# A change to a kernel

A Trainium2 kernel in Tile. Each change is traced through the code before it is run; then its result is given, and at the end why.

## The reference

~~~python
import jax, jax.numpy as jnp
from jax import lax
import numpy as np
D_MODEL = 1024
BATCH = 1
SEQ = 2048
DEPTH = 1
N_MIXERS = 2
N_MEM = 256
MIX_WIDTH = D_MODEL
MEM_HEADS = 4
MEM_WIDTH = MIX_WIDTH // 4
MEM_HEAD_DIM = MEM_WIDTH // MEM_HEADS
MAIN_WIDTH = MIX_WIDTH - MEM_WIDTH
MLA_HEADS = 12
QK_NOPE = 64
QK_ROPE = 32
V_HEAD = MAIN_WIDTH // MLA_HEADS
Q_LORA = (3 * D_MODEL) // 8
KV_LORA = D_MODEL // 4
ROPE_THETA = 10000.0
Q_BLOCK = 128
FNET_GROUPS = 4
FNET_GROUP_DIM = MAIN_WIDTH // FNET_GROUPS
EPS = 1e-6
MLA_IN = Q_LORA + KV_LORA + QK_ROPE + MEM_WIDTH + MIX_WIDTH
FNET_IN = MAIN_WIDTH + MEM_WIDTH + MIX_WIDTH
kernel_name = "hybrid_mla_fnet_memory_encoder"
def rmsnorm(x, g):
    xf = x.astype(jnp.float32)
    y = xf * lax.rsqrt(jnp.mean(xf * xf, axis=-1, keepdims=True) + EPS)
    return (y * g.astype(jnp.float32)).astype(x.dtype)
def rope_tables(positions):
    inv_freq = 1.0 / (ROPE_THETA ** (jnp.arange(0, QK_ROPE, 2, dtype=jnp.float32) / QK_ROPE))
    ang = positions.astype(jnp.float32)[..., None] * inv_freq
    return jnp.cos(ang), jnp.sin(ang)
def apply_rope(t, cos, sin):
    tf = t.astype(jnp.float32)
    t1, t2 = tf[..., : QK_ROPE // 2], tf[..., QK_ROPE // 2:]
    return jnp.concatenate([t1 * cos - t2 * sin, t2 * cos + t1 * sin], axis=-1).astype(t.dtype)
def mla_attention(q_nope, q_rope, k_nope, k_rope, v):
    B, S, H, _ = q_nope.shape
    nb = S // Q_BLOCK
    scale = 1.0 / float(np.sqrt(QK_NOPE + QK_ROPE))
    def to_blocks(t):
        return jnp.moveaxis(t.reshape((B, nb, Q_BLOCK) + t.shape[2:]), 1, 0)
    def one_block(args):
        qn, qr = args
        s = (jnp.einsum('bqhd,bkhd->bhqk', qn, k_nope)
             + jnp.einsum('bqhr,bkr->bhqk', qr, k_rope)).astype(jnp.float32) * scale
        p = jax.nn.softmax(s, axis=-1).astype(v.dtype)
        return jnp.einsum('bhqk,bkhd->bqhd', p, v)
    out = lax.map(one_block, (to_blocks(q_nope), to_blocks(q_rope)))
    return jnp.moveaxis(out, 0, 1).reshape(B, S, H * V_HEAD)
def memory_cross_attention(q_mem, mem, mem_norm_g, w_mem_kv):
    B, S, _ = q_mem.shape
    q = q_mem.reshape(B, S, MEM_HEADS, MEM_HEAD_DIM)
    kv = (rmsnorm(mem, mem_norm_g) @ w_mem_kv).reshape(B, mem.shape[1], 2, MEM_HEADS, MEM_HEAD_DIM)
    k, v = kv[:, :, 0], kv[:, :, 1]
    s = jnp.einsum('bshd,bmhd->bhsm', q, k).astype(jnp.float32) * (1.0 / float(np.sqrt(MEM_HEAD_DIM)))
    p = jax.nn.softmax(s, axis=-1).astype(v.dtype)
    return jnp.einsum('bhsm,bmhd->bshd', p, v).reshape(B, S, MEM_WIDTH)
def mla_layer(x, mem, cos, sin, norm_g, w_in, q_norm_g, kv_norm_g, w_uq, w_ukv,
              mem_norm_g, w_mem_kv, w_out):
    B, S, _ = x.shape
    h = rmsnorm(x, norm_g)
    proj = h @ w_in
    o1 = Q_LORA
    o2 = o1 + KV_LORA
    o3 = o2 + QK_ROPE
    o4 = o3 + MEM_WIDTH
    c_q, c_kv, k_rope = proj[..., :o1], proj[..., o1:o2], proj[..., o2:o3]
    q_mem, gate = proj[..., o3:o4], proj[..., o4:]
    q = (rmsnorm(c_q, q_norm_g) @ w_uq).reshape(B, S, MLA_HEADS, QK_NOPE + QK_ROPE)
    kv = (rmsnorm(c_kv, kv_norm_g) @ w_ukv).reshape(B, S, MLA_HEADS, QK_NOPE + V_HEAD)
    q_nope = q[..., :QK_NOPE]
    q_rope = apply_rope(q[..., QK_NOPE:], cos[:, :, None, :], sin[:, :, None, :])
    k_nope, v = kv[..., :QK_NOPE], kv[..., QK_NOPE:]
    k_rope = apply_rope(k_rope, cos, sin)
    attn = mla_attention(q_nope, q_rope, k_nope, k_rope, v)
    mem_out = memory_cross_attention(q_mem, mem, mem_norm_g, w_mem_kv)
    branch = jnp.concatenate([attn, mem_out], axis=-1) * jax.nn.silu(gate)
    return x + branch @ w_out
def fnet_layer(x, mem, norm_g, w_in, w_fnet, mem_norm_g, w_mem_kv, w_out):
    B, S, _ = x.shape
    h = rmsnorm(x, norm_g)
    proj = h @ w_in
    f = proj[..., :MAIN_WIDTH].reshape(B, S, FNET_GROUPS, FNET_GROUP_DIM).astype(jnp.float32)
    q_mem = proj[..., MAIN_WIDTH:MAIN_WIDTH + MEM_WIDTH]
    gate = proj[..., MAIN_WIDTH + MEM_WIDTH:]
    spec = jnp.fft.fft2(f, axes=(1, 3), norm='ortho').real
    mixed = jnp.einsum('bsgc,gcd->bsgd', spec, w_fnet.astype(jnp.float32))
    mixed = mixed.reshape(B, S, MAIN_WIDTH).astype(x.dtype)
    mem_out = memory_cross_attention(q_mem, mem, mem_norm_g, w_mem_kv)
    branch = jnp.concatenate([mixed, mem_out], axis=-1) * jax.nn.silu(gate)
    return x + branch @ w_out
def setup_inputs(seed: int = 0) -> dict:
    key = jax.random.key(seed)
    ks = jax.random.split(key, 24)
    f32 = jnp.float32
    def w(k, shape, fan_in):
        return jax.random.normal(k, shape, f32) * (fan_in ** -0.5)
    def gain(k, n):
        return 1.0 + 0.02 * jax.random.normal(k, (n,), f32)
    x = jax.random.normal(ks[0], (BATCH, SEQ, D_MODEL), f32)
    mem = jax.random.normal(ks[1], (BATCH, N_MEM, D_MODEL), f32)
    offsets = jax.random.randint(ks[2], (BATCH, 1), 0, 1024, dtype=jnp.int32)
    positions = (jnp.arange(SEQ, dtype=jnp.int32)[None, :] + offsets).astype(jnp.int32)
    return {
        "x": x,
        "mem": mem,
        "positions": positions,
        "norm_g_l0": gain(ks[3], D_MODEL),
        "w_in_l0": w(ks[4], (D_MODEL, MLA_IN), D_MODEL),
        "q_norm_g_l0": gain(ks[5], Q_LORA),
        "kv_norm_g_l0": gain(ks[6], KV_LORA),
        "w_uq_l0": w(ks[7], (Q_LORA, MLA_HEADS * (QK_NOPE + QK_ROPE)), Q_LORA),
        "w_ukv_l0": w(ks[8], (KV_LORA, MLA_HEADS * (QK_NOPE + V_HEAD)), KV_LORA),
        "mem_norm_g_l0": gain(ks[9], D_MODEL),
        "w_mem_kv_l0": w(ks[10], (D_MODEL, 2 * MEM_WIDTH), D_MODEL),
        "w_out_l0": w(ks[11], (MIX_WIDTH, D_MODEL), MIX_WIDTH),
        "norm_g_l1": gain(ks[12], D_MODEL),
        "w_in_l1": w(ks[13], (D_MODEL, FNET_IN), D_MODEL),
        "w_fnet_l1": w(ks[14], (FNET_GROUPS, FNET_GROUP_DIM, FNET_GROUP_DIM), FNET_GROUP_DIM),
        "mem_norm_g_l1": gain(ks[15], D_MODEL),
        "w_mem_kv_l1": w(ks[16], (D_MODEL, 2 * MEM_WIDTH), D_MODEL),
        "w_out_l1": w(ks[17], (MIX_WIDTH, D_MODEL), MIX_WIDTH),
        "final_norm_g": gain(ks[18], D_MODEL),
    }
def reference(x, mem, positions,
              norm_g_l0, w_in_l0, q_norm_g_l0, kv_norm_g_l0, w_uq_l0, w_ukv_l0,
              mem_norm_g_l0, w_mem_kv_l0, w_out_l0,
              norm_g_l1, w_in_l1, w_fnet_l1, mem_norm_g_l1, w_mem_kv_l1, w_out_l1,
              final_norm_g):
    cos, sin = rope_tables(positions)
    for i in range(DEPTH):
        if i % N_MIXERS == 0:
            x = mla_layer(x, mem, cos, sin, norm_g_l0, w_in_l0, q_norm_g_l0, kv_norm_g_l0,
                          w_uq_l0, w_ukv_l0, mem_norm_g_l0, w_mem_kv_l0, w_out_l0)
        else:
            x = fnet_layer(x, mem, norm_g_l1, w_in_l1, w_fnet_l1,
                           mem_norm_g_l1, w_mem_kv_l1, w_out_l1)
    return rmsnorm(x, final_norm_g)
_drawn_inputs = setup_inputs
def setup_inputs(seed=0):
    import zlib
    import numpy as np
    out = dict(_drawn_inputs(seed))
    spreads = {}
    factors = {'norm_g_l0': 8.0,
     'q_norm_g_l0': 8.0,
     'kv_norm_g_l0': 8.0,
     'mem_norm_g_l0': 8.0,
     'final_norm_g': 2.903}
    for name, (base, spread) in spreads.items():
        noise = np.random.default_rng([zlib.crc32(name.encode()), seed]).standard_normal(out[name].shape)
        drawn = base * np.exp(spread * noise) if base else spread * noise
        out[name] = __import__('jax').numpy.asarray(drawn.astype(out[name].dtype))
    for name, factor in factors.items():
        out[name] = (out[name] * factor).astype(out[name].dtype)
    return out
~~~

## The kernel

This version passes the check below. Parts that the changes do not touch are left out, as marked.

~~~python
from contextlib import ExitStack
import concourse.bass as bass
import concourse.tile as tile
from concourse import mybir
from concourse.masks import make_identity
from concourse._compat import with_exitstack
F16 = mybir.dt.float16
F32 = mybir.dt.float32
BF16 = mybir.dt.bfloat16
I32 = mybir.dt.int32
AF = mybir.ActivationFunctionType
ALU = mybir.AluOpType
AX = mybir.AxisListType
PSUM = bass.MemoryType.PSUM
P = 128
SEQ = 2048
# ... lines 17 to 22 left out
NOPE = 64
ROPE = 32
QKD = NOPE + ROPE
VD = 64
# ... lines 27 to 31 left out
NA = QL + ROPE
NB = KVL + QMEM
NPT = NT // 2
GATE = 1024
EPS = 1e-6
CH = 512
NCH = SEQ // CH
TPC = CH // P
WS = 64.0
IWS = 1.0 / WS
# ... lines 42 to 54 stand in the diff
MROW = 64.0
INV_FREQ = [1.0, 0.5623413324356079, 0.3162277638912201, 0.17782793939113617,
            0.10000000149011612, 0.05623412877321243, 0.03162277862429619, 0.017782794311642647,
            0.009999999776482582, 0.005623413249850273, 0.003162277862429619, 0.0017782794311642647,
            0.0010000000474974513, 0.000562341301701963, 0.0003162277862429619, 0.00017782794020604342]
PI = 3.141592653589793
TWO_PI_PARTS = [6.28125, 0.0019354820251464844, -1.7484555314695172e-07]
MAGIC = 12582912.0
@with_exitstack
def kernel_body(ctx: ExitStack, tc: tile.TileContext, a, out: bass.AP):
# ... lines 65 to 69 left out
    sb = ctx.enter_context(tc.tile_pool(name="sb", bufs=1))
    ps = ctx.enter_context(tc.tile_pool(name="ps", bufs=1, space=PSUM))
    pin = [False]
    class Ordered:
        def __init__(self, eng):
            self.eng = eng
        def __getattr__(self, name):
            f = getattr(self.eng, name)
            def g(*args, **kw):
                ins = f(*args, **kw)
                if pin[0]:
                    tc.keep_in_program_order(ins)
                return ins
            return g
# ... lines 84 to 97 stand in the diff
        if strict[0]:
            tc.keep_in_program_order(ins)
        return ins
    def transpose(o, i):
        ins = nc.tensor.transpose(o, i, ident)
        if strict[0]:
            tc.keep_in_program_order(ins)
    def stt(o, i0, s, i1, op0, op1):
        vec.scalar_tensor_tensor(out=o, in0=i0, scalar=s, in1=i1, op0=op0, op1=op1)
    def tsc(o, i, s1, s2, op0, op1):
        vec.tensor_scalar(out=o, in0=i, scalar1=s1, scalar2=s2, op0=op0, op1=op1)
    def acopy(o, i, scale=1.0):
        act.activation(o, i, AF.Copy, scale=scale)
    def evac_hilo(hi, lo, p, scale=1.0):
        acopy(hi, p, scale)
        if scale == 1.0:
            vec.tensor_tensor(lo, p, hi, op=ALU.subtract)
        else:
            stt(lo, p, scale, hi, ALU.mult, ALU.subtract)
# ... lines 117 to 122 left out
    ident16 = sb.tile([P, P], F16, name="ident16")
    vec.tensor_copy(ident16, ident)
    mh = sb.tile([P, 4, QKD + 2], F16, name="mrow")
    gps.memset(mh, 0.0)
    def max_row(dim, mr, k):
        tsc(mh[:, :, dim], mr, 1.0 / MROW, k, ALU.mult, ALU.add)
        pr = PT("m")
        for n in range(4):
            mm(pr[0:dim + 1, n * P:(n + 1) * P], mh[:, n, 0:dim + 1], ident16, n == 0, n == 3)
# ... lines 132 to 134 left out
    cT = sb.tile([P, 10, SEQ], F16, name="cT")
# ... lines 136 to 139 left out
    def rsqrt(v, r, t):
# ... lines 141 to 143 left out
        else:
            vec.tensor_tensor(t, r, r, op=ALU.mult)
            vec.tensor_tensor(t, t, v, op=ALU.mult)
        tsc(t, t, -0.5, 1.5, ALU.mult, ALU.add)
        vec.tensor_tensor(r, r, t, op=ALU.mult)
    def rsqrt_on(eng, v, r, t):
        gps.tensor_tensor(r, v, mhalf[:, 0:v.shape[-1]], op=ALU.pow)
        eng.tensor_tensor(t, r, r, op=ALU.mult)
        eng.tensor_tensor(t, t, v, op=ALU.mult)
        eng.tensor_scalar(out=t, in0=t, scalar1=-0.5, scalar2=1.5, op0=ALU.mult, op1=ALU.add)
        eng.tensor_tensor(r, r, t, op=ALU.mult)
    def rms_rows(src, junk, n, scale=1.0):
        st = T("st", [P, 4], F32)
        act.activation(junk, src, AF.Square, scale=scale, accum_out=st[:, 0:1])
        tsc(st[:, 1:2], st[:, 0:1], 1.0 / n, EPS, ALU.mult, ALU.add)
        rsqrt(st[:, 1:2], st[:, 2:3], st[:, 3:4])
        return st[:, 2:3]
    def row_norm(xn):
        hT = T("B", [P, 2, NK, P], F16)
        r = rms_rows(xn, hT[:, 0].rearrange("p k t -> p (k t)").bitcast(BF16), DM)
        vec.tensor_scalar(out=xn, in0=xn, scalar1=r, scalar2=None, op0=ALU.mult)
        return hT
    def row_T(xn, hT, scale=1.0):
        for hf in range(2):
            pt = PT("m")
# ... lines 169 to 172 left out
            evac_hilo(hT[:, 0, hf * 4:hf * 4 + 4, :], hT[:, 1, hf * 4:hf * 4 + 4, :], p3, scale)
    def split_w(hi, lo, src, s=WS):
        acopy(hi, src, s)
        stt(lo, src, s, hi, ALU.mult, ALU.subtract)
    def rope(t1, t2, c, s, pa, pb, pc):
        gps.tensor_tensor(pa, t1, c, op=ALU.mult)
        gps.tensor_tensor(pb, t2, s, op=ALU.mult)
        gps.tensor_tensor(pc, t1, s, op=ALU.mult)
        gps.tensor_tensor(t1, pa, pb, op=ALU.subtract)
        gps.tensor_tensor(pa, t2, c, op=ALU.mult)
        gps.tensor_tensor(t2, pa, pc, op=ALU.add)
# ... lines 184 to 187 left out
    def load_xT(t, cs=slice(0, DM)):
        if t not in raws:
            raws[t] = T("B", [P, DM], F32)
        load(raws[t][:, cs], a["xT"][t][:, cs])
    def load_w1(k):
        W1r[k] = T("B", [P, NW1], F32)
# ... lines 194 to 204 left out
    vec.tensor_scalar(out=gcol, in0=gcol, scalar1=WS, scalar2=None, op0=ALU.mult)
    rt = sb.tile([P, NT, 3], F32, name="rt")
    def stats(t):
        xs = T("V", [P, DM], F32)
        load(xs, x[t * P:(t + 1) * P, :])
        st = T("st", [P, 4], F32)
        act.activation(xs, xs, AF.Square, accum_out=st[:, 0:1])
        eng = vec if t < DVE_TO else gps
        eng.tensor_scalar(out=st[:, 1:2], in0=st[:, 0:1], scalar1=1.0 / DM, scalar2=EPS, op0=ALU.mult, op1=ALU.add)
        rsqrt_on(eng, st[:, 1:2], st[:, 2:3], st[:, 3:4])
        eng.tensor_scalar(out=rt[:, t, 0:1], in0=st[:, 2:3], scalar1=XW, scalar2=None, op0=ALU.mult)
# ... lines 216 to 226 left out
        vec.tensor_scalar(out=kf, in0=kf, scalar1=-MAGIC, scalar2=None, op0=ALU.add)
# ... lines 228 to 237 left out
        eng.tensor_tensor(dst[1], src, dst[0], op=ALU.subtract)
# ... lines 239 to 243 left out
    def x_steps(i):
# ... lines 245 to 251 left out
        def first():
# ... lines 253 to 275 left out
    def prod_mm(ps_, i, an, wn, start, stop, blk, cols=None, js=range(4), fill=None):
# ... lines 277 to 292 left out
    A = {}
# ... lines 294 to 345 left out
    def a_tile(c, j):
        if (c, j) not in A:
            A[(c, j)] = T("B", [P, TPC, 256], F32)
        return A[(c, j)]
# ... lines 350 to 353 left out
    rows = {}
    krT = [None]
    krn = [None]
    def post_norm(t, p, n, o, g):
        eng = vec if t < DVE_TO else gps
        st = T("st", [P, 4], F32)
        junk = rows[t][:, NA + KVL:NA + KVL + QL // 2].bitcast(BF16)
        act.activation(junk[:, 0:n], p, AF.Square, scale=rt[:, t, 0:1], accum_out=st[:, 0:1])
        eng.tensor_scalar(out=st[:, 1:2], in0=st[:, 0:1], scalar1=1.0 / n, scalar2=EPS, op0=ALU.mult, op1=ALU.add)
        rsqrt_on(eng, st[:, 1:2], st[:, 2:3], st[:, 3:4])
        eng.tensor_scalar(out=st[:, 2:3], in0=st[:, 2:3], scalar1=rt[:, t, 0:1], scalar2=None, op0=ALU.mult)
# ... lines 365 to 377 left out
    def post_b(t):
# ... lines 379 to 392 left out
        jobs = [(cT[:, :, t * P:(t + 1) * P], n.rearrange("p j c -> p (j c)"))]
        if i == TPC - 1:
            c = t // TPC
            jobs += [(krT[hl][:, c * CH:(c + 1) * CH].rearrange("p (j c) -> p j c", j=TPC),
                      krn[0][:, hl].rearrange("p j c -> p (j c)")) for hl in range(2)]
        late.append((point[0] + 6, jobs))
    late = []
    def post_c():
        while late and late[0][0] <= point[0]:
            for o, i in late.pop(0)[1]:
# ... lines 403 to 407 left out
    def load_mem(m):
        memT[m] = T("B", [P, DM], F32)
# ... lines 410 to 416 left out
    def load_wmem(j):
        wf = T("V", [P, 2, 2 * QMEM], F32)
        load(wf, a["w_mem_kv_l0"][j * 256:(j + 1) * 256, :].rearrange("(k p) c -> p k c", p=P))
        wt = wms[j] = T("B", [P, 2, 2, 2 * QMEM], F16)
# ... lines 421 to 425 left out
    def mem_acc(h, q):
        if h == 0 and q == 0:
            kmem[0] = T("V", [P, 2, 2, 2, NMEM], F16)
            gps.memset(kmem[0][NOPE:NOPE + 1, :, :, 1, :], -MROW)
            vmem[0] = T("cn", [P, 2, MHEADS, 2 * VD + 1], F16)
            gps.memset(vmem[0][:, :, :, 2 * VD:2 * VD + 1], 1.0 / BS)
        if q == 0:
            wms["p"] = (PT("pv"), PT("pv"))
        pp = wms["p"]
        for k in range(q * 4, q * 4 + 4):
            for m in range(2):
                mT = memT[m]
                for i in range(2):
# ... lines 439 to 450 left out
                    for n, (l, r) in enumerate(terms):
                        mm(o, l, r, st and n == 0, k == NK - 1 and n == 2)
        if q == 1:
            for i in range(2):
# ... lines 455 to 460 left out
                else:
                    p3 = pp[i][:, 0:QMEM].rearrange("p (h d) -> p h d", h=MHEADS)
                    evac_hilo(vmem[0][:, i, :, VD:2 * VD], vmem[0][:, i, :, 0:VD], p3, IWS)
    class Group:
        pass
    def max_steps(g):
        steps = []
        nkb = max(1, g.nkeys // 512)
        w = min(512, g.nkeys)
        g.mcol = None
        def part(qt, kb):
            def f():
                if g.mcol is None:
                    g.mcol = T("st", [P, TPC, nkb], F32)
                pm = PT("m")
                mm(pm[:, 0:w], g.qhi[0:g.kd, qt * P:(qt + 1) * P], g.khi(kb * w, w), True, True)
                vec.tensor_reduce(g.mcol[:, qt, kb:kb + 1], pm[:, 0:w], axis=AX.X, op=ALU.max)
            return f
        def fin():
            mr = T("st", [P, TPC], F32)
            if nkb > 1:
                vec.tensor_reduce(mr, g.mcol, axis=AX.X, op=ALU.max)
            else:
                vec.tensor_copy(mr, g.mcol.rearrange("p a b -> p (a b)"))
            acopy(g.qhi[g.dim:g.dim + 1, :], max_row(g.dim, mr, -LN16 / (g.scale * MROW)))
        for qt in range(TPC):
            for kb in range(nkb):
                steps.append(part(qt, kb))
# ... lines 489 to 518 stand in the diff
        for qt in range(TPC):
            b = qt * PVW
            o = g.pv[:, b:b + PVW]
            hi, lo = phl[:, 0, qt * P:(qt + 1) * P], phl[:, 1, qt * P:(qt + 1) * P]
# ... lines 523 to 528 stand in the diff
        o3 = g.pv[:, 0:TPC * PVW].rearrange("p (q w) -> p q w", q=TPC)
        rc = T("st", [P, TPC, 1], F32)
# ... lines 531 to 553 stand in the diff
    def mem_steps(t):
        st = {}
        W = 2 * VD + 1
        def qm():
            q = st["q"] = T("W1", [P, MHEADS, 2, P], F16)
            pt = PT("m")
            for i in range(2):
                transpose(pt[:, i * P:(i + 1) * P], qrow(t)[:, i * P:(i + 1) * P])
            for j in range(2):
                src = pt[j * 64:(j + 1) * 64, 0:2 * P].rearrange("p (i t) -> p i t", i=2)
                acopy(q[0:NOPE, j::2, :, :], src.unsqueeze(2).to_broadcast([NOPE, 2, 2, P]))
                vec.tensor_tensor(q[NOPE:P, j::2, 0, :], src, q[0:NOPE, j::2, 0, :], op=ALU.subtract)
        def kt(h, n, o, w):
            return kmem[0][0:NOPE + 1 if n else P, h // 2, h % 2, n, o:o + w]
        def mx():
            mc = T("st", [P, MHEADS], F32)
            for i in range(2):
                pm = PT("m")
                for j in range(2):
                    h = 2 * i + j
                    mm(pm[:, j * NMEM:(j + 1) * NMEM], st["q"][:, h, 0, :], kt(h, 0, 0, NMEM), j == 0, True)
                vec.tensor_reduce(mc[:, 2 * i:2 * i + 2], pm.rearrange("p (j k) -> p j k", j=2),
                                        axis=AX.X, op=ALU.max)
            st["mc"] = mc
        def fin():
            pr = max_row(NOPE, st["mc"], -LN16 / (SC_MEM * MROW))
            acopy(st["q"][NOPE:NOPE + 1, :, 1, :], pr.rearrange("p (h t) -> p h t", h=MHEADS))
        def sc():
            q = st["q"]
            if not mtile:
                mtile.append(T("V", [P, 2, 2, CH], F16))
            for u in range(2):
                s = PT(mtag[0])
                for h in range(MHEADS):
                    o = s[:, h * P:(h + 1) * P]
                    mm(o, kt(h, 0, u * P, P), q[:, h, 0, :], h == 0, False)
                    mm(o, kt(h, 1, u * P, P), q[0:NOPE + 1, h, 1, :], False, True)
                ph = mtile[0][:, u]
                act.activation(ph[:, 0, :], s, AF.Exp, scale=SC_MEM)
                act.activation(s, s, AF.Exp, scale=SC_MEM)
                vec.tensor_tensor(ph[:, 1, :], s, ph[:, 0, :], op=ALU.subtract)
        def pvs():
            o = PT(mtag[0])
            for h in range(MHEADS):
                b = h * PVW
                for u in range(2):
                    hi, lo = [mtile[0][:, u, n, h * P:(h + 1) * P] for n in range(2)]
                    vl, vh = vmem[0][:, u, h, 0:VD], vmem[0][:, u, h, VD:W]
                    mm(o[:, b:b + PVW], hi, vh, u == 0 and h == 0, False)
                    mm(o[:, b:b + VD], hi, vl, False, False)
                    mm(o[:, b:b + PVW], lo, vh, False, u == 1)
            o3 = o[:, 0:MHEADS * PVW].rearrange("p (q w) -> p q w", q=MHEADS)
            rc = T("st", [P, MHEADS, 1], F32)
            vec.reciprocal(rc, o3[:, :, VD:PVW])
# ... lines 608 to 621 stand in the diff
    qst = []
    Wp = {}
    Ws = {}
    def load_wp(p):
        su = T("cn", [P, 3, 2 * QKD], F32)
        nc.sync.dma_start(su, a["wuq"][p].rearrange("(k p) c -> p k c", p=P))
        sk = T("cn", [P, 2, 2 * P], F32)
        nc.sync.dma_start(sk, a["wukv"][p].rearrange("(k p) c -> p k c", p=P))
        Ws[p] = (su, sk)
    def prep_w(p):
        if p not in Ws:
            load_wp(p)
        su, sk = Ws.pop(p)
        wu = T("W1", [P, 2, 3, 2 * QKD], F16)
        split_w(wu[:, 0], wu[:, 1], su)
        wk = T("W1", [P, 2, 2, 2 * P], F16)
        split_w(wk[:, 0], wk[:, 1], sk)
# ... lines 639 to 646 stand in the diff
        for hd in range(2):
            for new, old in zip(Kt[p][hd], krT):
                if new is not old:
                    nc.sync.dma_start(new[NOPE:QKD, :], old[NOPE:QKD, :])
        krT[:] = Kt[p][0]
    def alloc_v(p):
        Vt[p] = [T("V", [P, NT, 2 * VD + 1], F16) for _ in range(2)]
        for hd in range(2):
            gps.memset(Vt[p][hd][:, :, 2 * VD:2 * VD + 1], 1.0 / BS)
    def prep_k(p, c):
        wk = Wp[p][1]
        pk = PT("m")
        sl = slice(c * CH, (c + 1) * CH)
        for k in range(2):
            whi = wk[:, 0, k, 0:P]
            wlo = wk[:, 1, k, 0:P]
            mm(pk, wlo, ckvT[:, 0, k, sl], k == 0, False)
            mm(pk, whi, ckvT[:, 1, k, sl], False, False)
            mm(pk, whi, ckvT[:, 0, k, sl], False, k == 1)
        for hd in range(2):
            hi, lo = Kt[p][hd]
            evac_hilo(hi[0:NOPE, sl], lo[0:NOPE, sl], pk[hd * 64:(hd + 1) * 64, :], IWS)
    def prep_v(p, c):
        wk = Wp[p][1]
        pk = PT("m")
        for i in range(4):
            t = c * 4 + i
            ts_ = slice(t * P, (t + 1) * P)
            for k in range(2):
# ... lines 676 to 678 left out
                mm(o, ckvT[:, 1, k, ts_], vhi, k == 0 and i == 0, False)
                mm(o, ckvT[:, 0, k, ts_], vlo, False, False)
                mm(o, ckvT[:, 0, k, ts_], vhi, False, k == 1)
        p4 = pk.rearrange("p (i h d) -> p i h d", i=4, h=2)
        for hd in range(2):
            v = Vt[p][hd]
            evac_hilo(v[:, c * 4:c * 4 + 4, VD:2 * VD], v[:, c * 4:c * 4 + 4, 0:VD], p4[:, :, hd, :], IWS)
    def prep_q_steps(p, c):
        hold = {}
        sl = slice(c * CH, (c + 1) * CH)
        NP = 2 * NOPE
        RP = 2 * ROPE
        def rope_nat():
            wu = Wp[p][0]
            pq = PT("m")
            for i in range(TPC):
                ts_ = slice((c * TPC + i) * P, (c * TPC + i + 1) * P)
                o = pq[:, i * RP:(i + 1) * RP]
                for k in range(3):
                    mm(o, cqT[:, 1, k, ts_], wu[:, 0, k, NP:], k == 0 and i == 0, False)
                    mm(o, cqT[:, 0, k, ts_], wu[:, 1, k, NP:], False, False)
                    mm(o, cqT[:, 0, k, ts_], wu[:, 0, k, NP:], False, k == 2)
            W = TPC * RP
            qn = T("cn", [P, W + 3 * P], F32)
            acopy(qn[:, 0:W], pq[:, 0:W], IWS)
            q4 = qn[:, 0:W].rearrange("p (t h d) -> p t h d", t=TPC, h=2)
            pa, pb, pc = [qn[:, W + n * P:W + (n + 1) * P].rearrange("p (t h f) -> p t h f", t=TPC, h=2)
                          for n in range(3)]
            t0 = c * TPC
            cs = ctab[:, t0:t0 + TPC, :].unsqueeze(2).to_broadcast([P, TPC, 2, 16])
            sn = stab[:, t0:t0 + TPC, :].unsqueeze(2).to_broadcast([P, TPC, 2, 16])
            rope(q4[:, :, :, 0:16], q4[:, :, :, 16:32], cs, sn, pa, pb, pc)
            if not qst:
                qst.append(T("B", [P, 2, 2, TPC, P], F16))
# ... lines 713 to 715 left out
            hi, lo = [n[:, :, hl, :, NOPE:QKD] for hl in range(2)]
            acopy(hi, qh)
            gps.tensor_tensor(lo, qh, hi, op=ALU.subtract)
            for hd in range(2):
                qt = Qt[(p, hd, c)] = T("W1", [P, 2, CH], F16)
                nc.sync.dma_start(qt.rearrange("p a (i c) -> p (a i) c", i=TPC),
                                  n[:, hd].rearrange("p a i c -> p (a i c)"), transpose=True)
        def nope():
            wu = Wp[p][0]
            pq = PT("m")
            for k in range(3):
                mm(pq, wu[:, 1, k, 0:NP], cqT[:, 0, k, sl], k == 0, False)
                mm(pq, wu[:, 0, k, 0:NP], cqT[:, 1, k, sl], False, False)
                mm(pq, wu[:, 0, k, 0:NP], cqT[:, 0, k, sl], False, k == 2)
            for hd in range(2):
                qt = Qt[(p, hd, c)]
                evac_hilo(qt[0:NOPE, 0, :], qt[0:NOPE, 1, :], pq[hd * NOPE:(hd + 1) * NOPE, :], IWS)
        return [rope_nat, nope]
    def mla_group(p, hd, c):
        g = Group()
        g.kd = QKD
        g.c, g.col = c, (p * 2 + hd) * VD
        g.nkeys, g.dim, g.scale = SEQ, QKD, SC_MLA
        hi, lo = Kt[p][hd]
        g.khi = lambda o, n, e=0: hi[0:QKD + e, o:o + n]
        g.klo = lambda o, n: lo[0:QKD, o:o + n]
        qt = Qt[(p, hd, c)]
        g.qhi, g.qlo = qt[:, 0, :], qt[:, 1, :]
# ... lines 744 to 751 stand in the diff
    point = [0]
    def fill():
        point[0] += 1
        post_c()
        if hq and (hq[0][0] <= point[0] or not fq):
            hq.pop(0)[1]()
        elif fq:
            f = fq.pop(0)
            if f is not None:
                f()
    Wg = {}
    wgt, wgr, wgs = {}, {}, {}
    scr = {"b": dram.tile([P, 4, 3, 2, 512], F16, name="scr_b")}
    def wg_load(j):
        r = wgr[j] = [T("B", [P, GATE], F32) for _ in range(2)]
        for b in range(2):
            load(r[b], w_in[(j + 4 * b) * P:(j + 4 * b + 1) * P, NW1:NW1 + GATE])
    def wg_put(name, j, dst, src, eng):
        Wg[(name, j)] = hilo((dst[:, 0], dst[:, 1]), src, eng)
    def wg_base(j, n):
        g = gcol[:, j + 4 * (n > 0):j + 4 * (n > 0) + 1]
        d = T("W1", [P, 2, 512], F16)
        split_w(d[:, 0], d[:, 1], wgr[j][n > 0][:, (n // 2) * 512:(n // 2 + 1) * 512], g)
        nc.sync.dma_start(scr["b"][:, j, n], d)
    def wg_sum(j, n):
# ... lines 777 to 779 left out
        if n == 0:
            gps.tensor_tensor(b11, b12, b11, op=ALU.subtract)
            acopy(b22, b22, gg)
            stt(b12, b12, g, b22, ALU.mult, ALU.subtract)
        elif n == 1:
            stt(b22, b11, g, b22, ALU.mult, ALU.subtract)
            wgt[j] = T("B", [P, 2, 2, 512], F16)
            wg_put("T2", j, wgt[j][:, 0], b22, gps)
        elif n == 2:
            d = wgt[j][:, 1]
            acopy(d[:, 0], b11, g)
            stt(d[:, 1], b11, g, d[:, 0], ALU.mult, ALU.subtract)
            Wg[("T1", j)] = (d[:, 0], d[:, 1])
        elif n == 3:
            wgs[j] = T("B", [P, 2, 2, 512], F16)
            wg_put("T3", j, wgs[j][:, 0], b12, gps)
        else:
            stt(b21, b21, gg, b22, ALU.mult, ALU.add)
            wg_put("T4", j, wgs[j][:, 1], b21, vec)
            wgr.pop(j)
    def wg_reload():
        for j in range(4):
            d = T("B", [P, 2, 2, 512], F16)
            nc.sync.dma_start(d, scr["b"][:, j, 0:2])
            for n, b in enumerate(("B11", "B21")):
                Wg[(b, j)] = (d[:, n, 0], d[:, n, 1])
        for j in range(0, 4, 2):
            d = T("B", [P, 2, 2, 512], F16)
# ... lines 808 to 812 left out
    def silu(src, t, h):
        tmp = T("B", [P, 2, 512], F32)
        th, e = tmp[:, 0], tmp[:, 1]
        act.activation(th, src, AF.Tanh, scale=rt[:, t, 1:2])
        act.activation(e, src, AF.Relu, scale=rt[:, t, 2:3])
        act.activation(th, th, AF.Abs)
        act.activation(e, e, AF.Exp, scale=-1.0)
        stt(e, src, rt[:, t, 1:2], e, ALU.mult, ALU.mult)
        for q in range(2):
            qs = slice(q * 256, (q + 1) * 256)
            o = a_row(t, 2 * h + q)
            if 2 * h + q < 3:
                stt(o, th[:, qs], 1.0, e[:, qs], ALU.add, ALU.mult)
            else:
                stt(e[:, qs], th[:, qs], 1.0, e[:, qs], ALU.add, ALU.mult)
                gps.tensor_tensor(o, o, e[:, qs], op=ALU.mult)
    def add(o, i0, i1):
        vec.tensor_tensor(o, i0, i1, op=ALU.add)
    def gate_pair(i, after={}):
        t0, t1 = 2 * i, 2 * i + 1
        X, Y, Z = PT("sc"), PT("sc"), PT("sc")
        num = [0]
        def run(ps_, an, wn, st, sp):
            prod_mm(ps_, i, an, wn, st, sp, wg, fill=fill)
# ... lines 837 to 839 left out
        q1, u2, u3 = [T("cn", [P, 512], F32) for _ in range(3)]
        if i:
            run(X, "A11", "B11", True, False)
            acopy(q1, X)
            run(Y, "S2", "T2", True, False)
            add(u2, Y, q1)
            run(Z, "S1", "T1", True, False)
            run(Y, "S3", "T3", False, False)
            add(u3, Y, q1)
            add(u3, u3, Z)
        else:
# ... lines 851 to 855 left out
            add(u3, u3, Z)
            run(X, "A11", "B11", True, False)
            acopy(q1, X)
            add(u3, u3, q1)
            add(u2, u2, q1)
        silu(u3, t1, 1)
        run(X, "A12", "B21", False, True)
        silu(X, t0, 0)
        run(Y, "A22", "T4", False, True)
        add(q1, q1, Y)
        silu(q1, t1, 0)
        run(Z, "S4", "B22", False, True)
        add(u2, u2, Z)
        silu(u2, t0, 1)
# ... lines 870 to 886 stand in the diff
        tr = [lambda m=m: mem_T(m) for m in range(2)]
        acc = [lambda h=h, q=q: mem_acc(h, q) for h in range(2) for q in range(2)]
        for f in (n[0], w[0], None, n[1], w[1], None, w[2], tr[0], w[3], tr[1], None, *acc):
            fq.extend([f, None])
    MEM_OFF = (0, 3, 7, 11, 14)
    mwave = {}
    for t in range(NT):
        for n in range(5):
            mwave[5 * t + MEM_OFF[n]] = (t, n)
    mwave = [mwave.get(n) for n in range(5 * NT + 16)]
    mst = {}
    def mem_upto(t):
        while mwave and (mwave[0] is None or mwave[0][0] <= t):
            w = mwave.pop(0)
            if w is None:
                if t == NT - 1:
                    fq.append(None)
                continue
            u, n = w
            fq.append(lambda u=u, n=n: mst.setdefault(u, mem_steps(u) if u not in mst else None)[n]())
# ... lines 907 to 915 left out
    for j in range(4):
        wq.append(lambda j=j: wg_load(j))
        wq.extend([lambda j=j, n=n: wg_base(j, n) for n in range(3)])
        wq.extend([lambda j=j, n=n: wg_sum(j, n) for n in range(5)])
    side = {}
    def fill1a(p):
        point[0] += 1
        post_c()
        for f in side.pop(p, ()):
            f()
        if p in (0, 1, 2, 3, 5, 6, 7) and fq and side["t"] > 2:
            f = fq.pop(0)
            if f is not None:
                f()
        if p in WG_AT and wq and side["t"] > 4:
            wq.pop(0)()
    mem_prep()
    for t in range(NT):
        strict[0] = t > 1
        pp = pps.get(t)
        if pp is None:
            side = {"t": t}
            add_ = lambda p, f: side.setdefault(p, []).append(f)
# ... lines 939 to 958 left out
            pp = [PT("sc"), None]
            gemm1a(pp, t, 0)
            post_a0(t, pp[0])
            pp[1] = PT("sc")
# ... lines 963 to 975 left out
    hq.append((point[0] + 4, lambda: post_b(NT - 1)))
    mem_upto(NT - 1)
    fq[:] = [f for g in fq for f in (g, *[None] * FQN)]
    wg_reload()
    for i, c in ((1, 0.5), (2, -1.0)):
        vec.tensor_scalar(out=rt[:, :, i:i + 1], in0=rt[:, :, 0:1], scalar1=c, scalar2=None, op0=ALU.mult)
    x_load(1)
    for i in range(NPT):
# ... lines 984 to 999 left out
        if i + 1 < NPT:
            for n, f in zip(X_AT, x_steps(i + 1)):
                hooks.setdefault(n, []).append(f)
        if i + 2 < NPT:
            hooks.setdefault(X_AT[2], []).append(lambda: x_load(i + 2))
# ... lines 1005 to 1007 left out
    while hq or fq:
# ... lines 1009 to 1011 left out
    def branch_T(i):
# ... lines 1013 to 1015 left out
        eng = gps if early else vec
        (a11, a12), (a21, a22) = [[[a_row(2 * i + t, 2 * h + q) for q in range(2)] for h in range(2)] for t in range(2)]
        def comb(out, x0, x1, op):
            for q in range(2):
                eng.tensor_tensor(out[q], x0[q], x1[q], op=op)
            return out
        def put(name, src, eng):
            n = T("V", [P, 2, H], F16)
            for q, r in enumerate(src):
                hilo((n[:, 0, q * 256:(q + 1) * 256], n[:, 1, q * 256:(q + 1) * 256]), r, eng)
            d = T("B" if name in ("A11", "A12") and not early else "W1", [P, 8, P], F16)
# ... lines 1027 to 1029 left out
        return [
            lambda: put("A11", a11, eng),
            lambda: put("A22", a22, eng),
            lambda: put("S1", comb(a22, a21, a22, ALU.add), gps),
            lambda: put("S3", comb(a21, a11, a21, ALU.subtract), gps),
            lambda: put("S2", comb(a11, a22, a11, ALU.subtract), gps),
            lambda: put("A12", a12, eng),
            lambda: put("S4", comb(a12, a12, a11, ALU.subtract), gps),
        ]
    order = [(p, hd, c) for p in range(NPAIR) for c in range(NCH) for hd in range(2)]
    cur = first["g"]
    wo_in = a["w_out_l0"]
    wot = {}
    wo_scr = dram.tile([7, P, 4, 2, 512], F16, name="wo_scr")
# ... lines 1044 to 1046 left out
    def wo_load(i):
        j, n = i // 2, i % 2
        r = raw[i] = T("B", [P, 2, 2, 256], F32)
# ... lines 1050 to 1052 left out
    def wo_split(i, b0, names):
        j, n = i // 2, i % 2
        st = {}
        def hi(b):
            def f():
                if "s" not in st:
                    st["s"] = T("B", [P, 2, 2, 256], F16)
                pool(gps.tensor_copy(st["s"][:, 0, b], raw[i][:, b0, b]))
            return f
        def lo(b):
            def f():
                s = st["s"]
                pool(gps.tensor_tensor(s[:, 1, b], raw[i][:, b0, b], s[:, 0, b], op=ALU.subtract))
# ... lines 1066 to 1068 left out
    def wo_steps(i):
# ... lines 1070 to 1072 left out
        def diff(n):
# ... lines 1074 to 1076 left out
            pool(gps.tensor_tensor(o, x0, x1, op=ALU.subtract))
# ... lines 1078 to 1081 left out
    def wo_get(name):
        b = WO_BLK.index(name)
        if b < 2:
            w = [T("B", [P, 2, 2, 512], F16) for _ in range(2)]
            parts = [w[k // 2][:, k % 2] for k in range(4)]
        else:
            o = 2 + 2 * b if b < 4 else 2 * b - 8
            c4 = cT[:, o:o + 2].rearrange("p b (k h c) -> p (b k) h c", k=2, h=2)
            parts = [c4[:, k] for k in range(4)]
        for k in range(4):
            nc.sync.dma_start(parts[k], wo_scr[b, :, k])
        wot[name] = parts
    def wo(name, k, hl):
# ... lines 1095 to 1103 stand in the diff
    for n, f in enumerate(branch_T(0)):
        wo_at.setdefault(BR_AT[0] + (BR_AT[1] + n * BR_AT[2]) // 16, []).append(((BR_AT[1] + n * BR_AT[2]) % 16, f))
    def wo_slots(gi):
        return wo_at.get(gi, ())
    for gi, (p, hd, c) in enumerate(order):
        slots = [[] for _ in range(16)]
        j = gi % 8
        if hd == 0:
            np_, nc_ = (p, c + 1) if c < NCH - 1 else (p + 1, 0)
            if p == NPAIR - 1 and c:
                np_, nc_ = p, c + 2
        if hd == 0 or gi == len(order) - 7:
            if hd:
                np_, nc_ = p, 2
            if np_ < NPAIR and nc_ < NCH:
                st = prep_q_steps(np_, nc_)
                for u, s in zip((2,11), st):
                    slots[u].append(s)
        if p + 1 < NPAIR:
            if j == 0:
                slots[8].append(lambda p=p: prep_w(p + 1))
                slots[12].append(lambda p=p: (alloc_k(p + 1), alloc_v(p + 1)))
            if j in (1, 3):
                for n, u in ((0, 3), (1, 11)):
                    slots[u].append(lambda p=p, cc=(j // 2) * 2 + n: prep_k(p + 1, cc))
            if j in (5, 7):
                for n, u in ((0, 3), (1, 11)):
                    slots[u].append(lambda p=p, cc=((j - 4) // 2) * 2 + n: prep_v(p + 1, cc))
        for u, f in wo_slots(gi):
            slots[u].append(f)
        if gi + 1 < len(order):
            hold = {}
            def mk(n, key):
                def f():
                    if "g" not in hold:
                        hold["g"] = mla_group(*key)
                        hold["s"] = max_steps(hold["g"])
                    hold["s"][n]()
                return f
            for n in range(16):
                slots[(n * 13) // 16 if True else n].append(mk(n, order[gi + 1]))
            slots[14].append(mk(16, order[gi + 1]))
        for u in range(16):
            stream.unit(cur, u)
            if gi >= WO_FIRST and ucount[0] % 8 in (1, 4, 7) and wo_todo:
                wo_todo.pop(0)()
# ... lines 1150 to 1153 left out
    stream.flush()
    SC = IWS / BS
    chain = [None]
    def prod(ps_, i, an, wn, start, stop, cols=None):
        args = (ps_, i, an, wn, start, stop, wo, cols)
        if chain[0] is None or start:
# ... lines 1160 to 1165 left out
    L, R = slice(0, 512), slice(512, DM)
# ... lines 1167 to 1170 left out
    for i in range(NT // 2):
# ... lines 1172 to 1174 left out
        y0, y1 = T("B", [P, DM], F32), T("B", [P, DM], F32)
        nc.sync.dma_start(y0, x[t0 * P:(t0 + 1) * P, :])
        nc.sync.dma_start(y1, x[t1 * P:(t1 + 1) * P, :])
        e0, e1 = T("B", [P, DM], F32), T("B", [P, DM], F32)
        p1, u2, u3 = e0[:, L], e0[:, R], e1[:, L]
        X, Y, Z = PT("pv" if i else "sc"), PT("sc"), PT("sc")
        prod(X, i, "A11", "B11", True, False)
        acopy(p1, X, SC)
        gps.tensor_tensor(y1[:, L], y1[:, L], p1, op=ALU.add)
        prod(Y, i, "S2", "T2", True, False)
        stt(u2, Y, SC, p1, ALU.mult, ALU.add)
        gps.tensor_tensor(y0[:, R], y0[:, R], u2, op=ALU.add)
        prod(Z, i, "S1", "T1", True, last)
        stt(y1[:, R], Z, SC, y1[:, R], ALU.mult, ALU.add)
        if last:
            stt(y0[:, R], Z, SC, y0[:, R], ALU.mult, ALU.add)
        for an in ("S3", "A12") if last else ("A12", "S3"):
            if an == "A12":
                prod(X, i, "A12", "B21", False, True)
                stt(y0[:, L], X, SC, y0[:, L], ALU.mult, ALU.add)
# ... lines 1195 to 1200 stand in the diff
                gps.tensor_tensor(y1[:, R], y1[:, R], u3, op=ALU.add)
        if not last:
            prod(Z, i, "S4", "B22", False, True)
            stt(y0[:, R], Z, SC, y0[:, R], ALU.mult, ALU.add)
            finish(t0, y0, e0)
        prod(Y, i, "A22", "T4", False, True)
        stt(y1[:, L], Y, SC, y1[:, L], ALU.mult, ALU.add)
        if not last:
            finish(t1, y1, e1)
    i, t0, t1 = NT // 2 - 1, NT - 2, NT - 1
    yg = T("B", [P, DM], F32)
# ... lines 1212 to 1214 left out
    def rstd(n0, n1):
        st = T("st", [P, 4], F32)
        vec.tensor_reduce(st[:, 0:1], sq[:, n0:n1], axis=AX.X, op=ALU.add)
        tsc(st[:, 1:2], st[:, 0:1], 1.0 / DM, EPS, ALU.mult, ALU.add)
# ... lines 1219 to 1228 left out
    for n in range(2):
        cs = slice(n * 256, (n + 1) * 256)
        ys = slice(512 + n * 256, 512 + (n + 1) * 256)
        Z = PT("pv" if n else "sc")
        prod(Z, i, "S4", "B22", True, True, cs)
        stt(y0[:, ys], Z[:, cs], SC, y0[:, ys], ALU.mult, ALU.add)
        square(y0, e0, ys, n + 1)
        vec.tensor_tensor(yg[:, ys], y0[:, ys], gf[:, ys], op=ALU.mult)
    r0 = rstd(0, 3)
    vec.tensor_scalar(out=yg[:, L], in0=yg[:, L], scalar1=r0, scalar2=None, op0=ALU.mult)
# ... lines 1239 to 1242 left out
def kernel(**inputs):
# ... lines 1244 to 1249 left out
    def put(name, a):
        a = _np.ascontiguousarray(a)
        arrays[f"in_{name}_dram"] = a
        aps[name] = nc.dram_tensor(f"in_{name}_dram", a.shape, mybir.dt.from_np(a.dtype),
                                   kind="ExternalInput").ap()
# ... lines 1255 to 1258 left out
    put("w1", _np.concatenate([w[:, 0:QL], w[:, QL + KVL:QL + KVL + ROPE], w[:, QL:QL + KVL],
                               w[:, QL + KVL + ROPE:NW1]], axis=1))
    put("xT", x.reshape(NT, P, NK, P).transpose(0, 3, 2, 1).reshape(NT, P, DM))
    put("gcols", _np.concatenate([_np.asarray(inputs[n]).reshape(NK, P).T
                                  for n in ("norm_g_l0", "mem_norm_g_l0")], axis=1))
    wuq = _np.asarray(inputs["w_uq_l0"]).reshape(QL, NPAIR, 2, QKD)
    put("wuq", _np.concatenate([wuq[..., :NOPE].reshape(QL, NPAIR, 2 * NOPE),
                                wuq[..., NOPE:].reshape(QL, NPAIR, 2 * ROPE)], axis=2).transpose(1, 0, 2))
    put("wukv", _np.asarray(inputs["w_ukv_l0"]).reshape(KVL, NPAIR, 2, 2, VD).transpose(1, 0, 3, 2, 4)
        .reshape(NPAIR, KVL, 4 * VD))
    put("posT", _np.asarray(inputs["positions"])[0].reshape(NT, P).T)
    put("inv_freq", _np.array(INV_FREQ, dtype=_np.float32))
    out = nc.dram_tensor("out_0_dram", (1, SEQ, DM), F32, kind="ExternalOutput").ap()
# ... lines 1272 to 1275 left out
~~~

## The check

Each version is built for the chip and then run in the instruction-level simulator with its race detector on. The run must end, and the outputs must be finite and agree with the reference within bounds. A version can fail by a data race, a semaphore race, a deadlock, NaN or inf, wrong values, a read of memory that it has not written, or a refusal by the build. The simulator fills memory that was never written with NaN and refuses most reads of bytes that still belong to an earlier tile. Tile gives a tile its slot at its first write; tiles of one tag take their slots in the order in which the code first writes them, while other ready work may be reordered; a deadlock over slots is found when the kernel is built.

## Change 1, to the kernel above

~~~diff
--- before.py
+++ after.py
@@ -42,13 +42,16 @@
 XS = 16.0
 XW = 1.0 / (XS * WS)
 BS = 1.0 / 16.0
+LAG = 3
+LAG_ROWS = 9
+P_HALVES = {"n": 10, "f": 4, "t": 8}
+P_GPS = (0, 2, 4, 6)
 PVW = VD + 1
 X_PART = {0: ((0, slice(0, 256)),), 1: ((0, slice(256, 1024)),), 2: ((1, slice(0, 512)),), 3: ((1, slice(512, 1024)),)}
 X_JOIN = 2
 DVE_TO = 4
 WO_FIRST = 2
 BR_AT = (46, 2, 2)
-A_AT = (0, 8, 24, 41)
 LN16 = 2.772588722239781
 SC_MLA = 1.0 / float(96.0 ** 0.5)
 SC_MEM = 1.0 / 8.0
@@ -84,14 +87,14 @@
     vec, act, gps = Ordered(nc.vector), Ordered(nc.scalar), Ordered(nc.gpsimd)
     dram = ctx.enter_context(tc.tile_pool(name="dram", bufs=1, space=bass.MemoryType.DRAM))
     TAGS = {"B": 29, "V": 4, "W1": 9, "cn": 4, "st": 4, "sm": 2,
-            "sc": 3, "m": 3, "pv": 2}
+            "x": 8}
     cnt = [0]
     def T(tag, shape, dt):
         cnt[0] += 1
         return sb.tile(shape, dt, tag=tag, bufs=TAGS[tag], name=f"{tag}_{cnt[0]}")
     def PT(tag):
         cnt[0] += 1
-        return ps.tile([P, 512], F32, tag=tag, bufs=TAGS[tag], name=f"ps_{tag}_{cnt[0]}")
+        return ps.tile([P, 512], F32, tag="x", bufs=TAGS["x"], name=f"ps_{tag}_{cnt[0]}")
     strict = [False]
     def mm(o, lhsT, rhs, start, stop):
         ins = nc.tensor.matmul(o, lhsT, rhs, start=start, stop=stop, skip_group_check=True)
@@ -489,30 +492,30 @@
         steps.append(fin)
         return steps
     ucount = [0]
+    def split_p(phl, pf):
+        eng = gps if ucount[0] % 8 in P_GPS else vec
+        ucount[0] += 1
+        eng.tensor_tensor(phl[:, 1, :], pf, phl[:, 0, :], op=ALU.subtract)
     def scores(g, u):
-        s = PT(g.sctag)
+        s = PT("sc")
         kl = g.klo(u * P, P)
         kh = g.khi(u * P, P)
         kh1 = g.khi(u * P, P, g.dim + 1 - g.kd)
         mm(s, kl, g.qhi[0:g.kd, :], True, False)
         mm(s, kh, g.qlo[0:g.kd, :], False, False)
         mm(s, kh1, g.qhi[0:g.dim + 1, :], False, True)
-        phl, pf = g.alloc()
-        if pf is None:
-            pf = s
+        phl, pf = p_half("n"), p_half("f")
         cast = g.last and u % 2 == 0
         if not cast:
             act.activation(phl[:, 0, :], s, AF.Exp, scale=g.scale)
         act.activation(pf, s, AF.Exp, scale=g.scale)
         if cast:
             vec.tensor_copy(phl[:, 0, :], pf)
-        eng = gps if ucount[0] % 8 in (0, 3, 6) else vec
-        ucount[0] += 1
-        eng.tensor_tensor(phl[:, 1, :], pf, phl[:, 0, :], op=ALU.subtract)
+        split_p(phl, pf)
         g.p[u] = phl
     def pv(g, u):
         if u == 0:
-            g.pv = PT(g.pvtag)
+            g.pv = PT("pv")
         phl = g.p.pop(u)
         last = u == g.nkeys // P - 1
         vl, vh = g.v(u)
@@ -523,6 +526,43 @@
             mm(o, hi, vh, u == 0 and qt == 0, False)
             mm(g.pv[:, b:b + VD], hi, vl, False, False)
             mm(o, lo, vh, False, last)
+    def scores_rows(g, u):
+        qt, kb = divmod(u, NCH)
+        q = slice(qt * P, (qt + 1) * P)
+        s = PT("sc")
+        kl, kh = g.klo(kb * CH, CH), g.khi(kb * CH, CH)
+        mm(s, g.qhi[0:g.kd, q], kl, True, False)
+        mm(s, g.qlo[0:g.kd, q], kh, False, False)
+        mm(s, g.qhi[0:g.kd, q], kh, False, True)
+        if kb == 0:
+            g.banks, g.mcol = [], T("st", [P, NCH], F32)
+        vec.tensor_reduce(g.mcol[:, kb:kb + 1], s, axis=AX.X, op=ALU.max)
+        g.banks.append(s)
+        if kb < NCH - 1:
+            return
+        nb = T("st", [P, 2], F32)
+        vec.tensor_reduce(nb[:, 0:1], g.mcol, axis=AX.X, op=ALU.max)
+        tsc(nb[:, 1:2], nb[:, 0:1], -g.scale, LN16, ALU.mult, ALU.add)
+        for k, s in enumerate(g.banks):
+            stream.at(max(0, k - 1), lambda k=k, s=s: exp_rows(g, qt * NCH + k, s, nb[:, 1:2]))
+    def exp_rows(g, u, s, bias):
+        phl, pf, tr = p_half("n"), p_half("f"), p_half("t")
+        act.activation(phl[:, 0, :], s, AF.Exp, scale=g.scale, bias=bias)
+        act.activation(pf, s, AF.Exp, scale=g.scale, bias=bias)
+        split_p(phl, pf)
+        nc.sync.dma_start(tr, phl.rearrange("p a c -> p (a c)"), transpose=True)
+        g.p[u] = tr
+    def pv_rows(g, u):
+        if u == 0:
+            g.pv = PT("pv")
+        tr = g.p.pop(u)
+        qt, kb = divmod(u, NCH)
+        o = g.pv[:, qt * PVW:(qt + 1) * PVW]
+        for j in range(TPC):
+            vl, vh = g.v(kb * TPC + j)
+            mm(o, tr[:, j], vh, u == 0 and j == 0, False)
+            mm(o[:, 0:VD], tr[:, j], vl, False, False)
+            mm(o, tr[:, TPC + j], vh, False, kb == NCH - 1 and j == TPC - 1)
     def evac(g):
         at = a_tile(g.c, g.col // 256)
         gs = at[:, :, g.col % 256:g.col % 256 + VD]
@@ -531,23 +571,29 @@
         vec.reciprocal(rc, o3[:, :, VD:PVW])
         vec.tensor_tensor(gs, o3[:, :, 0:VD], gs, op=ALU.mult)
         gps.tensor_tensor(gs, gs, rc.to_broadcast([P, TPC, VD]), op=ALU.mult)
-    LAG = 3
     class Stream:
         def __init__(self):
-            self.pending = []
+            self.jobs = []
+            self.n = self.seq = 0
+        def at(self, lag, f):
+            self.seq += 1
+            self.jobs.append((self.n + 1 + lag, self.seq, f))
+            self.jobs.sort(key=lambda e: e[:2])
+        def step(self):
+            self.n += 1
+            while self.jobs and self.jobs[0][0] <= self.n:
+                self.jobs.pop(0)[2]()
         def unit(self, g, u):
-            scores(g, u)
-            self.pending.append((g, u))
-            if len(self.pending) > LAG:
-                self.pop()
-        def pop(self):
-            g, u = self.pending.pop(0)
-            pv(g, u)
+            (scores_rows if g.rows else scores)(g, u)
+            self.at(LAG_ROWS if g.rows else LAG, lambda: self.values(g, u))
+            self.step()
+        def values(self, g, u):
+            (pv_rows if g.rows else pv)(g, u)
             if u == g.nkeys // P - 1:
                 evac(g)
         def flush(self):
-            while self.pending:
-                self.pop()
+            while self.jobs:
+                self.step()
     stream = Stream()
     mtile = []
     mtag = ["pv"]
@@ -608,14 +654,20 @@
             vec.tensor_tensor(qrow(t).rearrange("p (q w) -> p q w", q=MHEADS), o3[:, :, 0:VD],
                               rc.to_broadcast([P, MHEADS, VD]), op=ALU.mult)
         return [qm, mx, fin, sc, pvs]
-    upool = []
-    uidx = [0]
-    def mla_alloc():
-        if not upool:
-            upool.extend(T("B", [P, 1024], F32) for _ in range(4))
-        tl = upool[uidx[0] % 4]
-        uidx[0] += 1
-        return tl[:, 0:512].bitcast(F16).rearrange("p (a b) -> p a b", a=2), tl[:, 512:1024]
+    halves = {}
+    hidx = {"n": 0, "f": 0, "t": 0}
+    def p_half(kind):
+        if kind not in halves:
+            h = halves[kind] = []
+            for _ in range(P_HALVES[kind] // 2):
+                if kind == "f":
+                    tl = T("B", [P, 2, CH], F32)
+                else:
+                    tl = T("B", [P, 2, 2, CH] if kind == "n" else [P, 2, 8, P], F16)
+                h.extend((tl[:, 0], tl[:, 1]))
+        n = hidx[kind]
+        hidx[kind] = n + 1
+        return halves[kind][n % P_HALVES[kind]]
     Kt = {}
     Vt = {}
     Qt = {}
@@ -639,8 +691,7 @@
         Wp[p] = (wu, wk)
     def alloc_k(p):
         Kt[p] = [[T("B", [P, SEQ], F16) for _ in range(2)] if p or hd else list(krT) for hd in range(2)]
-        for hd in range(2):
-            gps.memset(Kt[p][hd][0][QKD:QKD + 1, :], -MROW)
+        gps.memset(Kt[p][1][0][QKD:QKD + 1, :], -MROW)
         if p:
             copy_kr(p)
     def copy_kr(p):
@@ -744,8 +795,7 @@
         g.v = lambda u: (Vt[p][hd][:, u, 0:VD], Vt[p][hd][:, u, VD:2 * VD + 1])
         g.p = {}
         g.last = (p, hd, c) == (NPAIR - 1, 1, NCH - 1)
-        g.pvtag, g.sctag = "pv", "sc"
-        g.alloc = mla_alloc
+        g.rows = hd == 0
         return g
     krT[:] = [T("B", [P, SEQ], F16), T("B", [P, SEQ], F16)]
     fq, hq = [], []
@@ -870,17 +920,18 @@
     FQN = 2
     X_AT = (0, 1, 2)
     WG_AT = (1, 2, 3, 5, 7)
-    spill = dram.tile([NCH, 3, P, TPC, 256], F32, name="spill")
+    spill = dram.tile([NCH, 4, P, TPC, 256], F32, name="spill")
     def spill_A(c):
         for j in (1, 2, 3):
-            nc.sync.dma_start(spill[c, j - 1], A.pop((c, j)))
+            put_A(j, c)
+    def put_A(j, c):
+        nc.sync.dma_start(spill[c, j], A.pop((c, j)))
     def reload_A(j, c):
-        nc.sync.dma_start(a_tile(c, j), spill[c, j - 1])
+        nc.sync.dma_start(a_tile(c, j), spill[c, j])
     first = {}
     def first_max():
         gps.memset(mh, 0.0)
         first["g"] = mla_group(0, 0, 0)
-        fq.extend(max_steps(first["g"]))
     def mem_prep():
         w = [lambda j=j: load_wmem(j) for j in range(4)]
         n = [lambda m=m: mem_norm(m) for m in range(2)]
@@ -1095,9 +1146,12 @@
         return wot[name][k][:, hl]
     wo_at = {}
     wo_todo = [f for i in range(8) for f in wo_steps(i)]
-    for n in range(12):
-        c, j = n % NCH, 1 + n // NCH
-        wo_at.setdefault(A_AT[j] + c, []).append((0, lambda j=j, c=c: reload_A(j, c)))
+    for j, c in ((j, c) for j in range(2) for c in range(NCH)):
+        g = 16 * j + 2 * c
+        wo_at.setdefault(g + 11, []).append((0, lambda j=j, c=c: put_A(j, c)))
+        wo_at.setdefault(g + 15, []).append((1, lambda j=j, c=c: reload_A(j + 1, c)))
+    for n, j in enumerate((0, 1, 3)):
+        wo_at.setdefault(41 + n, []).append((0, lambda j=j: reload_A(j, 0)))
     for n, name in enumerate(WO_BLK):
         g = (41 if n < 4 else 46) + n % 2
         wo_at.setdefault(g, []).append((5, lambda name=name: wo_get(name)))
@@ -1195,6 +1249,9 @@
                 if not last:
                     for f in branch_T(i + 1):
                         f()
+                    if i % 2 == 0 and i < 6:
+                        for j in (0, 1, 3):
+                            reload_A(j, i // 2 + 1)
             else:
                 prod(Y, i, "S3", "T3", False, False)
                 stt(u3, Y, SC, p1, ALU.mult, ALU.add)
~~~

### Trace

1. The hunks in order.
- Constants: `LAG_ROWS`, `P_HALVES`, `P_GPS` are added and `A_AT` goes.
- `TAGS`: PSUM tags sc/m/pv (3+3+2) become one tag `x` with 8 banks.
- `scores`: always tag sc, takes `p_half` buffers and calls `split_p`.
- New `scores_rows`, `exp_rows`, `pv_rows`: score rows with queries on partitions, two more `st` tiles, and a transposing DMA into `t` halves.
- `Stream`: a timed job list replaces `pending`.
- `p_half` replaces `upool`: 5+2+4 `B` tiles instead of 4.
- `alloc_k`: the -MROW memset is kept for hd 1 only.
- `mla_group`: `g.rows = hd == 0`.
- `spill` grows to 4 blocks, with `put_A` and `reload_A`; `first_max` drops its max steps.
- `wo_at`: new put/reload times, plus reloads in the final loop.

2. PSUM, eight banks, one tag. Each old tag was satisfiable by itself in code order, so at most 3+3+2 = 8 tiles were live in the old phases. Row groups hold `g.banks`, four banks at kb = 3. Exponentials then run at lags 0, 0, 1, 2. With T the step of the kb = 3 unit, banks 0 and 1 end at T, bank 2 at T+1 and bank 3 at T+2, while new banks arrive at T+1 and T+2. That gives four live, one or two `pv` tiles, and one or two transient "m" tiles. Two `pv` tiles overlap only in units 3 to 8 of an hd 1 group, where the row banks are already gone. The total stays within 8, and first writes follow code order, so the earliest blocked write always finds a bank.

3. Is `tr` read before it is written, or overwritten too early? `at` stores `self.n + 1 + lag`, so lag 0 runs in the same unit's step. For qt = 0, units 0..3 compute scores; exps 0 and 1 run at unit 3, exp 2 at 4, exp 3 at 5. `pv_rows` for u = 0..3 runs at units 9..12. `t` index 8 is taken at unit 11 and replaces index 0, read at unit 9; index 9 at unit 11 replaces index 1, read at 10; index 10 at 12 replaces 2, read at 11; index 11 at 13 replaces 3, read at 12. Every reuse comes after the old read, so eight `t` halves suffice. Last trip: exps of u = 12..15 run at units 15, 15, 16, 17, values at 21..24, which is unit 8 of the next group.

4. `n` halves: ten. An hd 1 phl lives 3 steps and at most two are taken per step, so at most about eight lie between. A row phl is read by the DMA issued in the same function. `f` halves are consumed inside the same call. Reuse hazards inside these long-lived tiles are ordered by tracked accesses.

5. The transpose. Input `phl.rearrange("p a c -> p (a c)")` is [128, 1024] F16 and output `tr` is [128, 8, 128]. `prep_q_steps` uses the same form, [128, 8, 128] from [128, 1024] on the same `nc.sync` queue. The Trainium skill's DMA page asks for a 2-byte dtype, an SBUF destination and HWDGE; all hold. `tr[:, j]` is keys j*128.. by queries for hi, and `tr[:, TPC + j]` for lo. The matmul gives [queries, 65], and `g.v(kb * TPC + j)` names the same keys.

6. Accumulation bits. `u == 0 and j == 0` is the only start in that bank. The Trainium skill's PSUM page says such a matmul clears the whole 2 KiB bank's bits, and later columns with clear bits are overwritten. For qt = 1, u = 4, the columns 65..129 are untouched, so the first `vh` product overwrites all 65 and `vl` adds to 64. 4*65 = 260 columns fit.

7. Softmax scale. The bias is -scale*max + LN16, so the exponent is scale*(s - max) + ln 16, and p is at most 16. The old path adds -mr + LN16/scale before scaling, which is equal. Keys' ones column 1/BS and `evac` are unchanged. `nb` is local to each call, and `k=k, s=s` bind the loop variables.

8. Row 96 of K for hd 0 no longer gets the -MROW memset. `scores_rows` calls `g.khi(kb * CH, CH)` with e = 0, hence `hi[0:96]`. `max_steps` still runs for row groups through `mk`, but also reads `g.khi(kb * w, w)`, 96 rows. Its `fin` writes q row 96, which `qhi[0:g.kd, q]` never reads. Only hd 1 reads row 96, and its memset stays. Group 0 loses its max steps and computes its own max in rows.

9. `st`, four slots. The next group's `mcol` lives all through the group. Rows add `g.mcol` (four units) and `nb` (up to two steps beyond). Unit 2 adds `rc` of the previous evac: three live. Unit 14 adds `mr`: next mcol, row mcol, mr. Does the shared name `g.mcol` clash? `max_steps` for a group ends in slot 14 before its own unit 0. No clash, and at most four slots.

10. A tiles. For j = 0 the last evac of chunk c belongs to group 9+2c and lands in group 10+2c, unit 2; `put_A(0, c)` is at 11+2c, slot 0. `reload_A(1, c)` is at 15+2c; the first user is group 16+2c, whose evac is in 17+2c. For j = 1: last evac in 26+2c, put at 27+2c, reload of 2 at 31+2c, used in 33+2c. `spill_A` now stores at index j, matching the reload. Chunk 0 needs (0,1,3) for `branch_T(0)` in group 46; they arrive at 41..43, and (0,2) is finished in group 42. In the final loop i = 0, 2, 4 reload chunks 1, 2, 3, which `branch_T(2)`, `(4)`, `(6)` read at i = 1, 3, 5.

11. `B`, 29 slots of 4096 bytes; the new tiles are each 2*2*512*2 or 2*512*4 = 4096, so space does not grow. Middle groups: 11 tiles of halves + 8 K + qst + 4 A = 24, leaving 5; before, at group 27, it was 4+8+1+12 = 25, leaving 4. Group 43: 11+4+7+4 weights = 26. In the final loop chunk c's four tiles are last read by `branch_T(i + 1)` before the reload. Peak there is near 26. The call of `spill_A` before group 0 is left out.

12. `ucount` now moves with exps, so `wo_todo` pops change: in a row group 4, 4, 7, 4, 4 (mod 8) occur, five pops, and five in the hd 1 group, instead of about six. From group 2 to 41 that is near 195. The length of `wo_steps` is left out, though it is likely below this.

13. `split_p` on GpSimd reads `pf` and `phl`, both SBUF. DMA to DRAM and back on `spill` is tracked, and `put_A` precedes its reload in code.

14. Forecast: no fault is met in printed lines. The riskiest new access is the rotation of `t` halves, closed by the lags 0, 0, 1, 2 of the exponentials (step 3). Remaining doubt lies in slot counts that touch left-out lines.

Verdict before the run: it passes the check (chance of passing: 82 in 100).

### Result

The version passed the check. It also gave the right result on a Trainium2 chip.

## Why change 1 passed

A near version produced NaN or inf:

~~~text
NonfiniteError: st_699_5656 has 832 nonfinite elements, 2.5390625%
~~~

From that version to this one:

~~~diff
--- before.py
+++ after.py
@@ -545,10 +545,12 @@
         tsc(nb[:, 1:2], nb[:, 0:1], -g.scale, LN16, ALU.mult, ALU.add)
         for k, s in enumerate(g.banks):
-            phl, pf, tr = p_half("n"), p_half("f"), p_half("t")
-            act.activation(phl[:, 0, :], s, AF.Exp, scale=g.scale, bias=nb[:, 1:2])
-            act.activation(pf, s, AF.Exp, scale=g.scale, bias=nb[:, 1:2])
-            split_p(phl, pf)
-            nc.sync.dma_start(tr, phl.rearrange("p a c -> p (a c)"), transpose=True)
-            g.p[qt * NCH + k] = tr
+            stream.at(max(0, k - 1), lambda k=k, s=s: exp_rows(g, qt * NCH + k, s, nb[:, 1:2]))
+    def exp_rows(g, u, s, bias):
+        phl, pf, tr = p_half("n"), p_half("f"), p_half("t")
+        act.activation(phl[:, 0, :], s, AF.Exp, scale=g.scale, bias=bias)
+        act.activation(pf, s, AF.Exp, scale=g.scale, bias=bias)
+        split_p(phl, pf)
+        nc.sync.dma_start(tr, phl.rearrange("p a c -> p (a c)"), transpose=True)
+        g.p[u] = tr
     def pv_rows(g, u):
         if u == 0:
@@ -572,21 +574,25 @@
     class Stream:
         def __init__(self):
-            self.pending = []
-            self.n = 0
+            self.jobs = []
+            self.n = self.seq = 0
+        def at(self, lag, f):
+            self.seq += 1
+            self.jobs.append((self.n + 1 + lag, self.seq, f))
+            self.jobs.sort(key=lambda e: e[:2])
+        def step(self):
+            self.n += 1
+            while self.jobs and self.jobs[0][0] <= self.n:
+                self.jobs.pop(0)[2]()
         def unit(self, g, u):
             (scores_rows if g.rows else scores)(g, u)
-            self.pending.append((self.n + (LAG_ROWS if g.rows else LAG), self.n, g, u))
-            self.n += 1
-            self.pending.sort(key=lambda e: e[:2])
-            while self.pending and self.pending[0][0] < self.n:
-                self.pop()
-        def pop(self):
-            _, _, g, u = self.pending.pop(0)
+            self.at(LAG_ROWS if g.rows else LAG, lambda: self.values(g, u))
+            self.step()
+        def values(self, g, u):
             (pv_rows if g.rows else pv)(g, u)
             if u == g.nkeys // P - 1:
                 evac(g)
         def flush(self):
-            while self.pending:
-                self.pop()
+            while self.jobs:
+                self.step()
     stream = Stream()
     mtile = []
~~~

The tightest place is the reuse of the eight `t` halves: `pv_rows` for unit u runs at unit u+9. In this version `stream.at(max(0, k - 1), ...)` delays the third and fourth exponentials. Index 10 is written at unit 12, after index 2 was read at 11; index 11 at 13, after index 3 was read at 12. Each half is read before reuse, through the last trip.

The near version took four halves inside `scores_rows`. At unit 11, indices 8 to 11 replaced 0 to 3, while values 2 and 3 were emitted only later, at 11 and 12; at unit 15 the same hit values 6 and 7. Tile keeps that written order, so no race appears: query tiles 0 and 1 simply get probabilities of tiles 2 and 3 for half their keys. With norm gains scaled by 8 the softmax is likely sharp, so a row whose weight lies in the lost keys can sum to zero in fp16 when the row that replaces it also holds nothing there. `vec.reciprocal(rc, ...)` then gives inf in an `st` tile. The message's numbers match `rc` as `evac` reads it through `rc.to_broadcast([P, TPC, VD])`: that operand has 128 * 4 * 64 = 32768 elements, 832 is 2.5390625% of them, and 832 is 13 * 64, that is 13 of the 512 values of `rc`, each repeated over the 64 columns. The deciding rule, that a rotating half must be read before its index returns, comes from the code.

The trace in hindsight. The forecast was right, and step 3 decided it: its unit numbers recount correctly, including `tr` index 10 at unit 12 and index 11 at unit 13. Step 12's "near 195" holds as well: groups 2 to 40, those before the first `wo_get` in group 41, are 39 groups at five pops each. Step 11's `B` totals and step 12's length of `wo_steps` rested on left-out lines; the pass shows that the slots and the pops suffice, for the PSUM tag of step 2 and the `st` tag of step 9 too, but it does not confirm the exact totals. The trace did not say that an early reuse would show as a zero denominator rather than a race.

To carry over. When a kernel rotates sub-buffers of long-lived tiles by its own index, list for each index the step of the write and of the last read of the index it replaces, counting bursts taken in one step and the order inside that step; Tile orders such accesses as written and reports no fault.
